# A change to a kernel

A Trainium2 kernel in Tile for eight cores. Each change is traced through the code before it is run; then its result is given, and at the end why.

## The inputs

From the reference program:

~~~python
D_MODEL = 1024
BATCH = 1
SEQ = 512
DEPTH = 1
RWKV_HEAD_DIM = 64
RWKV_HEADS = D_MODEL // (2 * RWKV_HEAD_DIM)
RWKV_WIDTH = RWKV_HEADS * RWKV_HEAD_DIM
DECAY_LORA = 64
ICLR_LORA = 64
GATE_LORA = 128
GN_EPS = 64e-5
N_DIR = 2
DA_HEAD_DIM = 64
DA_HEADS = D_MODEL // (4 * DA_HEAD_DIM)
DA_V_DIM = 2 * DA_HEAD_DIM
DA_QK_WIDTH = DA_HEADS * 2 * DA_HEAD_DIM
DA_V_WIDTH = DA_HEADS * DA_V_DIM
SUBLN_EPS = 1e-5
Q_BLOCK = 128
ROPE_THETA = 500000.0
ROPE_DIM = DA_HEAD_DIM // 4
D_FF = 4 * D_MODEL
PLE_DIM = 256
N_BRANCH = 2
RMS_EPS = 1e-6
RWKV_COLS = 3 * RWKV_WIDTH + N_DIR * DECAY_LORA + N_DIR * ICLR_LORA + GATE_LORA
DA_COLS = 2 * DA_QK_WIDTH + DA_V_WIDTH
GATE_COLS = N_BRANCH * D_MODEL
IN_COLS = RWKV_COLS + DA_COLS + GATE_COLS
kernel_name = "hybrid_rwkv7_diffattn_gated_encoder"
~~~

The reference program's inputs, by name, type and shape, before any split over the cores:

~~~text
x: bfloat16 [1, 512, 1024]
p: bfloat16 [1, 1, 512, 256]
norm_mix: bfloat16 [1, 1024]
w_in: bfloat16 [1, 1024, 5504]
shift_mu_prev: bfloat16 [1, 1920]
shift_mu_next: bfloat16 [1, 1920]
rwkv_w0: bfloat16 [1, 2, 512]
rwkv_w2: bfloat16 [1, 2, 64, 512]
rwkv_a0: bfloat16 [1, 2, 512]
rwkv_a2: bfloat16 [1, 2, 64, 512]
rwkv_g2: bfloat16 [1, 128, 512]
rwkv_k_k: bfloat16 [1, 512]
rwkv_k_a: bfloat16 [1, 512]
rwkv_r_k: bfloat16 [1, 8, 64]
rwkv_ln_w: bfloat16 [1, 512]
rwkv_ln_b: bfloat16 [1, 512]
rwkv_w_o: bfloat16 [1, 512, 1024]
da_lq1: bfloat16 [1, 64]
da_lk1: bfloat16 [1, 64]
da_lq2: bfloat16 [1, 64]
da_lk2: bfloat16 [1, 64]
da_subln_w: bfloat16 [1, 128]
da_w_o: bfloat16 [1, 512, 1024]
w_out: bfloat16 [1, 1024, 1024]
norm_ffn: bfloat16 [1, 1024]
w_ff1: bfloat16 [1, 1024, 4096]
w_ff2: bfloat16 [1, 4096, 1024]
norm_ple: bfloat16 [1, 1024]
w_ple_gate: bfloat16 [1, 1024, 1024]
w_ple_proj: bfloat16 [1, 256, 1024]
norm_final: bfloat16 [1024]
~~~

## The kernel

This version passes the check below. Parts that the changes do not touch are left out, as marked.

~~~python
import math
import numpy as np
import ml_dtypes
from concourse import mybir
import concourse.bass as bass
from concourse.kernels.custom_comms.operand import get_peer_info
from concourse.libnrt import PhysicalAddress, logical_to_physical_core_id
ALU = mybir.AluOpType
AF = mybir.ActivationFunctionType
BF = mybir.dt.bfloat16
F32 = mybir.dt.float32
ALL = ("core_a", "core_b", "hbm")
G8 = [list(range(8))]
def _rid_pnc(logical, arm):
    pa = PhysicalAddress.from_phys(logical_to_physical_core_id(logical, arm.node_id_4))
    return pa.rid, pa.pnc
def input_shard_spec():
    return {
        "x": (None, ALL, None),
        "p": (None, None, ALL, None),
        "rwkv_w0": (None, None, ALL),
        "rwkv_w2": (None, None, None, ALL),
# ... lines 23 to 33 left out
def _consts():
    b16 = ml_dtypes.bfloat16
    ident = np.eye(128, dtype=np.float32)
    part = np.arange(128)
    d, s = part // 64, part % 64
    t = np.arange(64)
    S, T = s[:, None], t[None, :]
    D = d[:, None]
# ... lines 42 to 71 left out
    one = np.ones((128, 128), np.float32)
    pieces = dict(ident=ident, m4=m4, ml=ml, mlt1=mlt1, eye2=eye2, blk=blk, rotT=rot.T, cosT=cosT, sinT=sinT, one=one)
    offs, cur, arrs = {}, 0, []
    for k, a in pieces.items():
# ... lines 76 to 82 left out
    return big, offs, scanm.astype(b16)
def kernel(tc, ins, outs):
    nc = tc.nc
    PE, V, A, P, SP = nc.tensor, nc.vector, nc.scalar, nc.gpsimd, nc.sync
    ds = bass.ds
    pid = nc.partition_id()
    big, offs, scanm_np = _consts()
    big_d = nc.inline_tensor(big)
    scanm_d = nc.inline_tensor(scanm_np)
    CE = math.exp(-0.5)
    with tc.sbuf_pool(name="sb", bufs=1) as sb, tc.psum_pool(name="ps", bufs=1) as pp:
        GROUPS = {
            "s0": ("loA", "hA"), "s1": ("hT", "f2_0"), "s2": ("w_gtb", "w_ff"), "s6": ("w_rw", "w_pg"), "s7": ("w_out", "fin"),
            "b0": ("thw", "lnv", "x1"), "b1": ("lw", "x2"), "b2": ("I_", "x3"), "b4": ("junk", "oo"),
            "d0": ("twd", "dq", "odw", "x1g"), "d1": ("tha", "gw", "n1_sq"), "d2": ("na", "x2g"), "d3": ("kf", "n2_sq"), "d4": ("sqk", "rv", "rn", "sq3"),
            "d5": ("dgk", "x3g"), "d6": ("kT", "mg"), "d7": ("warm", "mb"), "d8": ("prk",), "d10": ("e3", "yo"),
            "d11": ("sgd",), "f0": ("AM", "f1"), "f1": ("PTs", "fR0"), "t1": ("t1", "lno"), "t2": ("t2", "oR"),
            "zu": ("xn", "ZU"), "g0": ("ZR", "f2_1"), "g1": ("ZV", "f2_2"), "gg2": ("Vt", "f2_3"), "wd8": ("w_do", "dgo"), "gg3": ("NBt", "fR2"), "gg4": ("KTt", "fR3"),
        }
        TAGS = {n: g for g, ns in GROUPS.items() for n in ns}
        ROT = {"Xr": 4, "Tmr": 4, "Umr": 4, "pe": 4, "u": 2, "dm": 4}
        def T(name, shape, dt=BF, rot=None):
            if rot:
                return sb.tile(shape, dt, name=name, tag=rot, bufs=ROT[rot])
            return sb.tile(shape, dt, name=name, tag=TAGS.get(name, name))
        def PS(tag, shape=(128, 512), dt=F32):
            return pp.tile(list(shape), dt, name="ps_" + tag, tag=tag, bufs={"r": 5, "o": 3}[tag])
        def nosync(after, before):
            tc.add_manual_dep(after.ins, before.ins.name,
                              mybir.DependencyInfo(mybir.DependencyClass.NoSync, mybir.DependencyReason.DATA), reason="order")
        tanhs = []
        def ld(dst, src, eng=SP):
            return eng.dma_start(out=dst, in_=src)
        def after(later, first):
            tc.add_manual_dep(later.ins, first.ins.name,
                              mybir.DependencyInfo(mybir.DependencyClass.Sync, mybir.DependencyReason.DATA), reason="queue")
            return later
        ET = mybir.EngineType
        with tc.manual_schedule(engines={ET.PE, ET.DVE, ET.Activation, ET.SP}):
            warm = T("warm", [128, 512])
            V.memset(warm[:], 0.0)
            psw = PS("o")
            for i in range(9):
                PE.matmul(psw[:], warm[:, 0:128], warm[:], start=True, stop=True)
            cst = T("cst", [128, big.shape[1]])
            pa = T("pa", [15, 128])
            pa2 = T("pa2", [24, 128])
            pb = T("pb", [15, 64])
            w_rw = T("w_rw", [128, 8, 832])
            w_lora, w_k, w_rv = w_rw[:, :, 0:384], w_rw[:, :, 384:448], w_rw[:, :, 448:576]
            w_qk, w_dv = w_rw[:, :, 576:704], w_rw[:, :, 704:832]
            wv = ins["w_in"][0].rearrange("(k p) f -> p k f", p=128)
            mup, mun = ins["shift_mu_prev"], ins["shift_mu_next"]
            x_own = T("x_own", [64, 1024])
            w2b = T("w2b", [128, 128])
            a2b = T("a2b", [128, 128])
            w2s = T("w2s", [128, 64])
            a2s = T("a2s", [128, 64])
            g2 = T("g2", [128, 64])
            ld(x_own[:], ins["x"][0])
            ld(cst[:, 0:128], big_d[:, 0:128], A)
            ld(pa[0:8, :], ins["norm_mix"][0].rearrange("(a b) -> a b", b=128), A)
            ld(pb[0:3, :], mup[0, 0:1536].rearrange("(a b) -> a b", b=512)[:, ds(pid * 64, 64)])
            ld(pb[3:6, :], mun[0, 0:1536].rearrange("(a b) -> a b", b=512)[:, ds(pid * 64, 64)])
            ld(pb[6:8, :], ins["rwkv_w0"][0])
            ld(pb[8:10, :], ins["rwkv_a0"][0])
            ld(w_lora, wv[:, :, 1536:1920])
            for i, nme in enumerate(("rwkv_k_k", "rwkv_k_a", "rwkv_ln_w", "rwkv_ln_b")):
                ld(pb[10 + i:11 + i, :], ins[nme][0:1, :])
            ld(pb[14:15, :], ins["rwkv_r_k"][0, 0:1, :])
            ld(pa[14:15, :], ins["da_subln_w"][0:1, :])
            ld(w_k, wv[:, :, ds(pid * 64 + 512, 64)])
            ld(w_rv[:, :, 0:64], wv[:, :, ds(pid * 64, 64)])
            ld(pa[8:11, :], mup[0, 1536:1920].rearrange("(a b) -> a b", b=128), P)
            ld(pa[11:14, :], mun[0, 1536:1920].rearrange("(a b) -> a b", b=128), P)
            ld(w2s[:], ins["rwkv_w2"][0].rearrange("d r c -> (d r) c"), P)
            ld(a2s[:], ins["rwkv_a2"][0].rearrange("d r c -> (d r) c"), P)
            C = {k: cst[:, o:o + n] for k, (o, n) in offs.items()}
            ident = C["ident"]
            nhalf = T("nhalf", [128, 4], F32)
            V.memset(nhalf[:], -0.5)
            epsb = T("epsb", [128, 1], F32)
            V.memset(epsb[:], 1e-6)
            dmy = T("dmy", [128, 1], F32)
            neg1 = T("neg1", [128, 1], F32)
            V.memset(neg1[:], -1.0)
            V.memset(w2b[:], 0.0)
            V.memset(a2b[:], 0.0)
            ones = T("ones", [128, 128])
            V.memset(ones[:], 1.0)
            ones32 = T("ones32", [64, 128], F32)
            V.memset(ones32[:], 1.0)
            Pst = T("Pst", [128, 8, 64])
            V.memset(Pst[0:64, 0, :], 0.0)
            V.memset(Pst[64:128, 7, :], 0.0)
            m64 = T("m64", [64, 64])
            V.memset(m64[:], 1.0 / 64)
            m1024 = T("m1024", [128, 128])
            V.memset(m1024[:], 1.0 / 1024)
            m128 = T("m128", [128, 128])
            V.memset(m128[:], 1.0 / 128)
            scanm = T("scanm", [128, 512])
            V.memset(scanm[:], 1.0)
            V.memset(scanm[:, 0::64], 0.0)
            E1 = T("E1", [128, 8, 65])
            V.memset(E1[:, :, 0:1], 1.0)
            V.memset(E1[:, :, 64:65], 1.0)
            def pad(name, M=128):
                u = T(name, [128, 514], rot="u")
                V.memset(u[0:M, 0:1], 0.0)
                V.memset(u[0:M, 513:514], 0.0)
                return u
            u_k, u_rv = pad("u_k", 64), pad("u_rv")
            ss = T("ss", [64, 1], F32)
            rs = T("rs", [64, 1], F32)
            junk = T("junk", [64, 1024])
            A.activation(junk[:], x_own[:], AF.Square, accum_out=ss[:])
            V.tensor_scalar(ss[:], ss[:], 1.0 / 1024, 1e-6, op0=ALU.mult, op1=ALU.add)
            P.tensor_tensor(rs[:], ss[:], nhalf[0:64, 0:1], op=ALU.pow)
            ps = PS("o", (128, 8), BF)
            PE.transpose(ps[:], pa[0:8, :], ident[0:8, 0:8])
            gmix = T("gmix", [128, 8], F32)
            V.tensor_copy(gmix[:], ps[:])
            epsc = T("epsc", [128, 4], F32)
            V.memset(epsc[:, 0:1], 64e-5)
            V.memset(epsc[:, 1:2], 1e-6)
            V.memset(epsc[:, 2:3], 1e-5)
            xn = T("xn", [64, 1024])
            V.tensor_scalar(xn[:], x_own[:], rs[:], None, op0=ALU.mult)
            ps = PS("r", (128, 512), BF)
            for k in range(8):
                PE.transpose(ps[:, k * 64:(k + 1) * 64], xn[:, k * 128:(k + 1) * 128], ident[0:64, 0:64])
            hO = T("hO", [128, 8, 64])
            V.tensor_tensor(hO[:], ps[:].rearrange("p (k f) -> p k f", k=8),
                            gmix[:].unsqueeze(2).to_broadcast([128, 8, 64]), op=ALU.mult)
            hT = T("hT", [128, 8, 512])
            loA = T("loA", [128, 8, 192])
            lo = T("lo", [128, 192])
            with tc.collective(replica_groups=G8, shared_outs=[hT[:], loA[:]], sems=2) as cc:
                r0, r1 = cc.sems
                i0 = cc.remote_dma_broadcast_einops(hT[:], hO[:].rearrange("p k f -> p (k f)"), remote_sem=r0, repeat="R p f -> S p R f")
                ps = PS("r", (128, 192))
                for j in range(3):
                    for k in range(8):
                        PE.matmul(ps[:, j * 64:j * 64 + 64], w_lora[:, k, j * 128:j * 128 + 128], hO[:, k, :],
                                  start=(k == 0), stop=(k == 7))
                lo_ev = A.copy(lo[:], ps[:])
                i1 = cc.remote_dma_broadcast_einops(loA[:], lo[:], remote_sem=r1, repeat="R p f -> S p R f")
                cc.wait_inc(r0, i0, acquire=[hT[:]])
                cc.wait_inc(r1, i1, acquire=[loA[:]])
            hTv = hT[:].rearrange("p r (k t) -> p r k t", k=8)
            loV = loA[:].rearrange("p r (j t) -> p r j t", j=3)
            head = pid // 2
            after(ld(w_rv[:, :, 64:128], wv[:, :, ds(pid * 64 + 1024, 64)]), lo_ev)
            ld(w_qk[:, :, 0:64], wv[:, :, ds(pid * 64 + 1920, 64)])
            ld(w_qk[:, :, 64:128], wv[:, :, ds(pid * 64 + 2432, 64)])
            ld(w_dv, wv[:, :, ds(head * 128 + 2944, 128)])
            ld(cst[:, 128:], big_d[:, 128:])
            ld(g2[:], ins["rwkv_g2"][0])
            w_gtb = T("w_gtb", [128, 8, 1024])
            w_gta = T("w_gta", [128, 8, 1024])
            def wload(name, cols, k=8, src=None):
                t = T(name, [128, k, cols])
                ld(t[:], src)
                return t
            p_own = T("p_own", [64, 256])
            ld(p_own[:], ins["p"][0, 0])
            for i, nme in enumerate(("norm_ffn", "norm_ple")):
                ld(pa2[8 * i:8 + 8 * i, :], ins[nme][0].rearrange("(a b) -> a b", b=128))
            ld(pa2[16:24, :], ins["norm_final"].rearrange("(a b) -> a b", b=128))
            lam4 = T("lam4", [128, 4, 64])
            for i, nme in enumerate(("da_lq1", "da_lk1", "da_lq2", "da_lk2")):
                ld(lam4[:, i, :], ins[nme][0:1, :].to_broadcast([128, 64]))
            for q in range(2):
                ld(w_gtb[:, :, q * 512:(q + 1) * 512], wv[:, :, 4480 + q * 512:4480 + (q + 1) * 512])
            for q in range(2):
                ld(w_gta[:, :, q * 512:(q + 1) * 512], wv[:, :, 3456 + q * 512:3456 + (q + 1) * 512])
            w_pp = wload("w_pp", 1024, 2, src=ins["w_ple_proj"][0].rearrange("(k p) f -> p k f", p=128))
            w_do = wload("w_do", 1024, 4, src=ins["da_w_o"][0].rearrange("(k p) f -> p k f", p=128))
            w_ro = wload("w_ro", 1024, 4, src=ins["rwkv_w_o"][0].rearrange("(k p) f -> p k f", p=128))
            w_out = T("w_out", [128, 8, 1024])
            for q in range(2):
                ld(w_out[:, :, q * 512:(q + 1) * 512],
                   ins["w_out"][0].rearrange("(k p) f -> p k f", p=128)[:, :, q * 512:(q + 1) * 512])
            ps = PS("o", (128, 56), BF)
            PE.transpose(ps[:, 0:15], pa[:], ident[0:15, 0:15])
            PE.transpose(ps[0:64, 40:55], pb[:], ident[0:15, 0:15])
            PE.transpose(ps[64:128, 40:55], pb[:], ident[0:15, 0:15])
            pc = T("pc", [128, 56], F32)
            V.tensor_copy(pc[:, 0:15], ps[:, 0:15])
            V.tensor_copy(pc[:, 40:55], ps[:, 40:55])
            ps = PS("o", (128, 512), BF)
            for k in range(8):
                PE.transpose(ps[:, k * 64:k * 64 + 64], x_own[:, k * 128:k * 128 + 128], ident[0:64, 0:64])
            psw = PS("o")
            for i in range(5):
# ... lines 279 to 281 left out
            MUP = {"wd": 8, "ad": 9, "gd": 10, "r": 40, "k": 41, "v": 42}
            MUN = {"wd": 11, "ad": 12, "gd": 13, "r": 43, "k": 44, "v": 45}
            KK, KA, LNW, LNB, RK, SUB, GF, GP, GO = 50, 51, 52, 53, 54, 14, 0, 8, 16
            c0 = T("c0", [128, 12], F32)
            V.tensor_tensor(c0[:, 0:3], pc[:, 8:11], pc[:, 11:14], op=ALU.add)
            V.tensor_tensor(c0[:, 3:6], pc[:, 40:43], pc[:, 43:46], op=ALU.add)
            V.tensor_scalar(c0[:, 0:6], c0[:, 0:6], -1.0, 1.0, op0=ALU.mult, op1=ALU.add)
            C0 = {"wd": 0, "ad": 1, "gd": 2, "r": 3, "k": 4, "v": 5}
            hp = T("hp", [128, 8], F32)
            for j, base in ((0, 46), (1, 48)):
                V.tensor_scalar(hp[0:64, j:j + 1], pc[0:64, base:base + 1], 0.5, None, op0=ALU.mult)
                V.tensor_scalar(hp[64:128, j:j + 1], pc[64:128, base + 1:base + 2], 0.5, None, op0=ALU.mult)
            V.tensor_scalar(hp[:, 2:3], pc[:, KA:KA + 1], 0.5, None, op0=ALU.mult)
            V.tensor_scalar(hp[:, 3:4], pc[:, KA:KA + 1], -0.5, 1.0, op0=ALU.mult, op1=ALU.add)
            V.tensor_tensor(hp[:, 5:6], pc[:, KK:KK + 1], pc[:, KK:KK + 1], op=ALU.mult)
            V.tensor_scalar(hp[:, 4:5], pc[:, SUB:SUB + 1], 0.8, None, op0=ALU.mult)
            def cols(nm, sl):
                return (c0[sl, C0[nm]:C0[nm] + 1], pc[sl, MUP[nm]:MUP[nm] + 1], pc[sl, MUN[nm]:MUN[nm] + 1])
            def diag3(nm, base=None):
                out = []
                for j, col in enumerate(cols(nm, slice(0, 128))):
                    t = T(f"dg_{nm}{j}", [128, 128])
                    V.tensor_scalar(t[:], (ident if base is None else base[:]), col, None, op0=ALU.mult)
                    out.append(t[:])
                return out
            def diag_dup(nm):
                out = []
                for j, col in enumerate(cols(nm, slice(0, 64))):
                    t = T(f"dg_{nm}{j}", [64, 128])
                    V.tensor_scalar(t[:].rearrange("p (a b) -> p a b", a=2),
                                    ident[0:64, 0:64].unsqueeze(1).to_broadcast([64, 2, 64]), col, None, op0=ALU.mult)
                    out.append(t[:])
                return out
            dg = {"wd": diag3("wd"), "k": diag_dup("k")}
            for d in range(2):
                o = slice(d * 64, d * 64 + 64)
                V.tensor_copy(a2b[o, o], a2s[o, :])
                V.tensor_copy(w2b[o, o], w2s[o, :])
            dg["ad"] = diag3("ad", a2b)
            dg["r"] = diag_dup("r")
            dg["v"] = []
            for j, col in enumerate(cols("v", slice(64, 128))):
                t = T(f"dg_v{j}", [128, 64])
                V.tensor_scalar(t[64:128, :], ident[64:128, 64:128], col, None, op0=ALU.mult)
                dg["v"].append(t[64:128, :])
            dg["gd"] = diag3("gd")
            rkw = T("rkw", [128, 64])
            V.tensor_scalar(rkw[:], ones[:, 0:64], pc[:, RK:RK + 1], None, op0=ALU.mult)
            cen = T("cen", [64, 64])
            V.tensor_tensor(cen[:], ident[0:64, 0:64], m64[:], op=ALU.subtract)
            def proj_mm(ps, w, ks, M=128):
                for k in ks:
                    PE.matmul(ps[0:M, :].rearrange("p (r t) -> p r t", r=8), w[:, k, :], hTv[:, :, k, :],
                              start=(k == 0), stop=(k == 7))
            def shift(u, mats, rows, ps):
                for j, o in enumerate((1, 0, 2)):
                    PE.matmul(ps, mats[j], u[rows, o:o + 512], start=(j == 0), stop=(j == 2))
            def shift_lo(j, mats, tag="r"):
                ps = PS(tag)
                pv = ps[:].rearrange("p (r t) -> p r t", r=8)
                PE.matmul(pv, mats[0], loV[:, :, j, :], start=True, stop=False)
                PE.matmul(pv[:, :, 1:64], mats[1], loV[:, :, j, 0:63], start=False, stop=False)
                PE.matmul(pv[:, 1:8, 0:1], mats[1], loV[:, 0:7, j, 63:64], start=False, stop=False)
                PE.matmul(pv[:, :, 0:63], mats[2], loV[:, :, j, 1:64], start=False, stop=False)
                PE.matmul(pv[:, 0:7, 63:64], mats[2], loV[:, 1:8, j, 0:1], start=False, stop=True)
                return ps
            def ch(t):
                return t[:].rearrange("p (n c) -> p n c", n=8)
            ps_uk = PS("r")
            proj_mm(ps_uk, w_k, range(8), 64)
            A.copy(u_k[0:64, 1:513], ps_uk[0:64, :])
            ps_wd = shift_lo(0, dg["wd"])
            twd = T("twd", [128, 512])
            A.activation(twd[:], ps_wd[:], AF.Tanh)
            ps_k = PS("r")
            shift(u_k, dg["k"], slice(0, 64), ps_k[:])
            ps_z = PS("r")
            PE.matmul(ps_z[0:64, :], w2b[:, 0:64], twd[:], start=True, stop=True)
            PE.matmul(ps_z[64:128, :], w2b[:, 64:128], twd[:, ::-1], start=True, stop=True)
            thw = T("thw", [128, 512], F32)
            A.activation(thw[:], ps_z[:], AF.Tanh, scale=0.5, bias=hp[:, 0:1])
            kT = T("kT", [128, 512])
            V.tensor_copy(kT[:], ps_k[:])
            sqk = T("sqk", [64, 512])
            V.scalar_tensor_tensor(sqk[:], kT[0:64, :], hp[0:64, 5:6], kT[0:64, :], op0=ALU.mult, op1=ALU.mult)
            lw = T("lw", [128, 512], F32)
            V.tensor_scalar(lw[:], thw[:], -0.5 * CE, -0.5 * CE, op0=ALU.mult, op1=ALU.add)
            ps_a = shift_lo(1, dg["ad"])
            tha = T("tha", [128, 512])
            A.activation(tha[:], ps_a[:], AF.Tanh, scale=0.5, bias=hp[:, 1:2])
            ps_rv = PS("r")
            ps4 = PS("o", (128, 4))
            for t4 in range(4):
                PE.matmul(ps4[:, t4:t4 + 1], sqk[:, t4 * 128:t4 * 128 + 128], ones[0:64, 0:1], start=True, stop=True)
            proj_mm(ps_rv, w_rv, range(8))
            rk4 = T("rk4", [128, 4], F32)
            V.tensor_scalar(rk4[:], ps4[:], 1e-24, None, op0=ALU.max)
            rk_pow = P.tensor_tensor(rk4[:], rk4[:], nhalf[:], op=ALU.pow)
            I_ = T("I_", [128, 512], F32)
            V.tensor_tensor_scan(I_[:], scanm[:], lw[:], 0.0, op0=ALU.mult, op1=ALU.add)
            na = T("na", [128, 512])
            V.tensor_scalar(na[:], tha[:], -0.5, -0.5, op0=ALU.mult, op1=ALU.add)
            e3 = T("e3", [128, 512])
            If, Ir = I_[0:64, :], I_[64:128, ::-1]
            A.activation(e3[0:64, :], If, AF.Exp, scale=-1.0)
            A.activation(e3[64:128, :], Ir, AF.Exp, scale=-1.0)
            A.activation(E1[0:64, :, 1:65], If.rearrange("p (n c) -> p n c", n=8), AF.Exp)
            A.activation(E1[64:128, :, 0:64], Ir.rearrange("p (n c) -> p n c", n=8), AF.Exp)
            A.copy(u_rv[:, 1:513], ps_rv[:])
            WC = T("WC", [128, 8], F32)
            A.activation(WC[:], I_[:, 63::64], AF.Exp)
            dgk = T("dgk", [128, 4, 128])
            for t4 in range(4):
                V.tensor_scalar(dgk[:, t4, :], ident, rk4[:, t4:t4 + 1], None, op0=ALU.mult)
            ps_q = PS("o")
            proj_mm(ps_q, w_qk, range(0, 3))
# ... lines 398 to 400 left out
            ZR = T("ZR", [128, 8, 2, 64])
# ... lines 402 to 418 left out
            def quads(h):
                for j in range(4):
                    for lo_, hi in ((0, 64), (64, 128)):
                        yield j, h * 4 + j, lo_, hi, slice(j * 64, j * 64 + 64)
            def each():
                for n in range(8):
                    for d in range(2):
                        yield n, d * 64, d * 64 + 64
            def c4(ap):
                return ap.rearrange("p (n c) -> p n c", n=4)
            def bc(c, n=8):
                return c.unsqueeze(1).to_broadcast([128, n, 64])
            eye = C["eye2"]
            strict, incl = C["m4"][:, 0:64], C["m4"][:, 64:128]
            AB = T("AB", [128, 8, 64])
# ... lines 434 to 444 left out
            def seed(h):
                hs = slice(h * 4, h * 4 + 4)
                pA, pB = pAB[h]
                V.tensor_tensor(AB[:, hs], c4(pA[:]), bc(strict, 4), op=ALU.mult)
                V.tensor_tensor(Tm[:, hs], c4(pB[:]), bc(C["ml"][:, 0:64], 4), op=ALU.mult)
                V.tensor_tensor(Tm[:, hs], Tm[:, hs], bc(eye, 4), op=ALU.add)
                V.transpose(Um[:, hs].rearrange("p n c -> p (n c)"), Tm[:, hs].rearrange("p n c -> p (n c)"))
            seed(0)
# ... lines 453 to 458 left out
            prk = T("prk", [128, 512])
            nosync(P.tensor_scalar(kf[:], tha[:], hp[:, 2:3], hp[:, 3:4], op0=ALU.mult, op1=ALU.add), rk_pow)
            P.tensor_tensor(kd[:], kT[:], kf[:], op=ALU.mult)
            kt_op = P.tensor_tensor(kt[:], kd[:], e3[:], op=ALU.mult)
# ... lines 463 to 468 left out
            AM = T("AM", [128, 8, 3, 64])
            ZV = T("ZV", [128, 8, 2, 64])
# ... lines 471 to 476 left out
            S = {}
            def flat(t):
                return t[:].rearrange("p n c -> p (n c)")
            def f_r():
                for h in hv:
                    P.tensor_tensor(ZR[h, :, 1, :], ch(rT)[h], iv[hv.index(h)], op=ALU.mult)
                P.tensor_tensor(prk[:], rT[:], kd[:], op=ALU.mult)
            def f_q():
                proj_mm(ps_q, w_qk, range(7, 8))
                A.copy(qk[:], ps_q[:])
            def f_rope():
                ps = PS("o")
                PE.matmul(ps[:], C["rotT"], qk[:], start=True, stop=True)
                V.tensor_tensor(t2[:], ps[:], C["sinT"], op=ALU.mult)
                P.tensor_tensor(t1[:], qk[:], C["cosT"], op=ALU.mult)
                P.tensor_tensor(qr[:], t1[0:64, :], t2[0:64, :], op=ALU.add)
                P.tensor_tensor(kr[:], t1[64:128, :], t2[64:128, :], op=ALU.add)
            def f_dv(ks):
                def f():
                    if ks[0] == 0:
                        S["dv"] = PS("o")
                    proj_mm(S["dv"], w_dv, ks)
                    if ks[-1] == 7:
                        A.copy(vdT[:], S["dv"][:])
                return f
            def f_dvt():
                ps = PS("r", (128, 512), BF)
                for tt in range(4):
                    PE.transpose(ps[:, tt * 128:tt * 128 + 128], vdT[:, tt * 128:tt * 128 + 128], ident)
                A.copy(vd[:].rearrange("p a b -> p (a b)"), ps[:])
            def f_am(i, src, idx, mask):
                def f():
                    ps = PS("r")
                    for n, lo_, hi in each():
                        PE.matmul(ps[lo_:hi, n * 64:n * 64 + 64], src[lo_:hi, n * 64:n * 64 + 64], ZR[lo_:hi, n, idx, :],
                                  start=True, stop=True)
                    V.tensor_tensor(AM[:, :, i, :], ch(ps), bc(mask), op=ALU.mult)
                return f
            def f_vt():
                ps = PS("r")
                for n, lo_, hi in each():
                    PE.matmul(ps[lo_:hi, n * 64:n * 64 + 64], vT[:, n * 64:n * 64 + 64], cen[:], start=True, stop=True)
                A.copy(flat(Vt), ps[:])
            def f_tr(dst, src):
                def f():
                    ps = PS("r", (128, 512), BF)
                    for n, lo_, hi in each():
                        PE.transpose(ps[lo_:hi, n * 64:n * 64 + 64], src(n, lo_, hi), ident[lo_:hi, lo_:hi])
                    A.copy(dst, ch(ps))
                return f
            def f_akv():
                ps = PS("r")
                for n, lo_, hi in each():
                    PE.matmul(ps[lo_:hi, n * 64:n * 64 + 64], AM[lo_:hi, n, 1, :], Vt[lo_:hi, n, :], start=True, stop=True)
                A.copy(ZV[:, :, 1, :], ch(ps))
            def f_gd(_):
                S["g"] = shift_lo(2, dg["gd"], "o")
            def f_sgd():
                A.activation(sgd[:], S["g"][:], AF.Tanh, scale=0.5)
                P.tensor_scalar(sgd[:], sgd[:], 0.5, 0.5, op0=ALU.mult, op1=ALU.add)
            def f_g2():
                ps = PS("r")
                PE.matmul(ps[0:64, :], g2[:], sgd[:], start=True, stop=True)
                A.copy(gT[:], ps[0:64, :])
            def f_bon():
                S["b"] = PS("o")
                PE.matmul(S["b"][0:64, :], rkw[:], prk[:], start=True, stop=True)
            def f_bon1():
                V.tensor_tensor(bon[:], S["b"][0:64, :], vT[:], op=ALU.mult)
            def f_bon2():
                V.tensor_scalar(bon[:], bon[:], pc[0:64, LNB:LNB + 1], None, op0=ALU.add)
            def f_bon3():
                b = P.tensor_tensor(bon[:], bon[:], gT[:], op=ALU.mult)
                nosync(b, S["pst"])
                nosync(b, S["dm2"])
                gw = S["gw"] = T("gw", [64, 512])
                V.tensor_scalar(gw[:], gT[:], pc[0:64, LNW:LNW + 1], None, op0=ALU.mult)
            def f_sc(qt):
                def f():
                    S["s", qt] = PS("o")
                    PE.matmul(S["s", qt][:], qr[:, qt * 128:qt * 128 + 128], kr[:], start=True, stop=True)
                return f
            def f_mx(qt):
                def f():
                    mx = S["x", qt] = T(f"mx{qt}", [128, 1], F32)
                    V.reduce_max(mx[:], S["s", qt][:], axis=mybir.AxisListType.X)
                    V.tensor_scalar(mx[:], mx[:], -1.0, None, op0=ALU.mult)
                return f
            def f_ex(qt):
                def f():
                    pe = S["p", qt] = T(f"pe{qt}", [128, 512], rot="pe")
                    sm = S["m", qt] = T(f"sm{qt}", [128, 1], F32)
                    A.activation(pe[:], S["s", qt][:], AF.Exp, bias=S["x", qt][:], accum_out=sm[:])
                return f
            def f_nm(qt, eng=P):
                def f():
                    sm = S["m", qt]
                    V.reciprocal(sm[:], sm[:])
                    dm = S["d", qt] = T(f"dm{qt}", [128, 128], rot="dm")
                    S[f'dm{qt}'] = eng.tensor_scalar(dm[:], ident, sm[:], None, op0=ALU.mult)
                return f
            def f_tp(qt, cp=None):
                def f():
                    ps = PS("r")
                    for kt_ in range(4):
                        PE.matmul(ps[:, kt_ * 128:kt_ * 128 + 128], S["p", qt][:, kt_ * 128:kt_ * 128 + 128], S["d", qt][:],
                                  start=True, stop=True)
                    (cp or A.copy)(PTs[:, :, qt * 128:qt * 128 + 128], ps[:].rearrange("p (a b) -> p a b", a=4))
                return f
            gates = T("gates", [128, 16, 64])
            GS = {}
            def f_gate(w, hf, i0, i1):
                def f():
                    if i0 == 0:
                        GS[hf] = PS("o") if hf else [PS("r", (128, 256)) for _ in range(2)]
                    for i in range(i0, i1):
                        m, k = i // 8, i % 8
                        ps = GS[hf]
                        if not hf:
                            ps, m = ps[m // 4], m % 4
                        c = i // 8 * 128
                        PE.matmul(ps[:, m * 64:m * 64 + 64], w[:, k, c:c + 128], hO[:, k, :], start=(k == 0), stop=(k == 7))
                    if i1 == 64 and hf:
                        f_gt(hf)
                return f
            def f_gt(hf):
                A.activation(gates[:, hf * 8:hf * 8 + 8].rearrange("p m t -> p (m t)"), GS[hf][:], AF.Tanh, scale=0.5)
            pph = T("pph", [128, 512])
            def f_pt():
                ps = PS("o", (128, 128), BF)
                for k in range(2):
                    PE.transpose(ps[:, k * 64:k * 64 + 64], p_own[:, k * 128:k * 128 + 128], ident[0:64, 0:64])
                S["pT"] = T("pT", [128, 128])
                A.copy(S["pT"][:], ps[:])
            def f_pph(ms):
                if ms[0] == 0:
                    S["pp"] = PS("o")
                ps = S["pp"]
                for m in ms:
                    for k in range(2):
                        PE.matmul(ps[:, m * 64:m * 64 + 64], w_pp[:, k, m * 128:m * 128 + 128], S["pT"][:, k * 64:k * 64 + 64],
                                  start=(k == 0), stop=(k == 1))
                if ms[-1] == 7:
                    A.activation(pph[:], ps[:], AF.Copy, scale=0.5)
            def f_sig(h, *steps):
                z = GS[0][h][:]
                for i in steps or (0, 1, 2):
                    if i == 0:
                        A.activation(z, z, AF.Exp, scale=-1.0)
                    elif i == 1:
                        A.activation(z, z, AF.Ln, bias=1.0)
                    else:
                        A.activation(gates[:, h * 4:h * 4 + 4].rearrange("p m t -> p (m t)"), z, AF.Exp, scale=-1.0)
            ls = T("ls", [128, 4], F32)
            lt = T("lt", [128, 2, 64], F32)
            pc2 = T("pc2", [128, 24], F32)
            def f_pc2():
                ps = PS("o", (128, 24), BF)
                PE.transpose(ps[:], pa2[:], ident[0:24, 0:24])
                V.tensor_copy(pc2[:], ps[:])
            def pre_ln():
                A.preload_act_table_set("natural_log_exp_and_others")
            def f_lam():
                nosync(P.tensor_tensor(lt[:], lam4[:, 0::2, :], lam4[:, 1::2, :], op=ALU.mult), kt_op)
                V.reduce_sum(ls[:, 0:2], lt[:], axis=mybir.AxisListType.X)
                A.activation(ls[:, 0:2], ls[:, 0:2], AF.Exp)
                P.tensor_tensor(ls[:, 2:3], ls[:, 1:2], ls[:, 0:1], op=ALU.subtract)
                P.tensor_scalar(ls[:, 3:4], ls[:, 2:3], -0.2, None, op0=ALU.add)
            def gb(i0, i1):
                return f_gate(w_gtb, 1, i0, i1)
            def ga(i0, i1):
                return f_gate(w_gta, 0, i0, i1)
            fills = [
                [lambda: seed(1), f_q],
# ... lines 651 to 661 left out
            def pflat(ap):
                return ap.rearrange("p n c -> p (n c)")
            for li in range(1, 6):
                for h in range(2):
                    Tc = Th[h]
                    X = T(f"X{li}_{h}", [128, 4, 64], rot="Xr")
# ... lines 668 to 679 left out
                    psn = PS("r", (128, 256))
                    PE.matmul(psn[:], ident, pflat(src), start=True, stop=False)
                    for j, n, lo_, hi, cs in quads(h):
                        rhs = X[lo_:hi, j, :] if li < 5 else Uc[lo_:hi, j, :]
# ... lines 684 to 691 left out
            ZU = T("ZU", [128, 8, 2, 64])
# ... lines 693 to 711 left out
            GT = T("GT", [128, 8, 64])
            V.tensor_tensor(GT[:], ch(psg), bc(eye), op=ALU.add)
            psh = PS("r")
            for n, lo_, hi in each():
# ... lines 716 to 719 left out
            H = T("H", [128, 7, 64])
# ... lines 721 to 724 left out
            QT = T("QT", [128, 8, 64])
            def f_qt():
                S["q"] = PS("r")
                for n, lo_, hi in each():
                    PE.matmul(S["q"][lo_:hi, n * 64:n * 64 + 64], ZU[lo_:hi, n, 0, :], AM[lo_:hi, n, 0, :], start=True, stop=True)
            def f_qt2():
                V.tensor_tensor(QT[:], ch(S["q"]), ZR[:, :, 1, :], op=ALU.add)
            oT = T("oT", [128, 512])
            def f_pv(qt):
                if qt == 0:
                    S["o"] = [PS("o", (128, 256)) for _ in range(2)]
                cs = slice(qt * 128, qt * 128 + 128)
                ps = S["o"][qt // 2]
                for kt_ in range(4):
                    PE.matmul(ps[:, cs.start % 256:cs.start % 256 + 128], vd[:, kt_, :], PTs[:, kt_, cs], start=(kt_ == 0), stop=(kt_ == 3))
                if qt % 2:
                    V.tensor_copy(oT[:, cs.start - 128:cs.stop], ps[:])
            w_ff = T("w_ff", [128, 8192])
            w_f1 = w_ff[:, 0:4096].rearrange("p (k f) -> p k f", k=8)
            w_f2 = w_ff[:, 4096:8192].rearrange("p (k f) -> p k f", k=4)
            ld(w_f1, ins["w_ff1"][0].rearrange("(k p) f -> p k f", p=128))
            def f_y(*ns):
                def f():
                    if "y" not in S:
                        S["y"] = PS("r")
                    for n in ns:
                        o = S["y"][0:64, n * 64:n * 64 + 64]
                        PE.matmul(o, ZU[:, n, 1, :], AM[:, n, 0, :], start=True, stop=False)
                        PE.matmul(o, Vt[:, n, :], AM[:, n, 2, :], start=False, stop=False)
                        PE.matmul(o, Pst[:, n, :], QT[:, n, :], start=False, stop=True)
                return f
# ... lines 756 to 765 left out
            for i in range(7):
                if i == 0:
                    ph = psh[:, 0:64]
                else:
                    psh = PS("r", (128, 64))
                    for lo_, hi, n in ((0, 64, i), (64, 128, 7 - i)):
                        PE.matmul(psh[lo_:hi, :], ident[lo_:hi, lo_:hi], H[lo_:hi, i, :], start=True, stop=False)
                        PE.matmul(psh[lo_:hi, :], GT[lo_:hi, n, :], Pse[lo_:hi, i, :], start=False, stop=True)
                    ph = psh[:]
# ... lines 775 to 785 left out
            dq = T("dq", [64, 512])
            A.activation(dq[:], psy[0:64, :], AF.Square)
            f_nm(3, V)()
            f_tp(2, V.tensor_copy)()
# ... lines 790 to 797 left out
            lnv = T("lnv", [64, 512], F32)
            A.activation(lnv[:], ps[0:64, :], AF.Ln, bias=epsc[0:64, 0:1])
            f_pv(3)
            rv = T("rv", [64, 512])
            A.activation(rv[:], lnv[:], AF.Exp, scale=-0.5)
            oR = T("oR", [128, 8, 64])
            yR = T("yR", [64, 8, 64])
            with tc.collective(replica_groups=G8, shared_outs=[oR[:], yR[:]], sems=2) as cc:
                io = cc.remote_dma_broadcast_einops(oR[:], oT[:].rearrange("p (s f) -> p s f", s=8), remote_sem=cc.sems[0], rearrange="R p S f -> S p R f")
                V.tensor_tensor(yo[:], yo[:], rv[:], op=ALU.mult)
                yo_ev = V.tensor_tensor(yo[:], yo[:], bon[:], op=ALU.add)
                iy = cc.remote_dma_broadcast_einops(yR[:], yo[:].rearrange("p (s f) -> p s f", s=8), remote_sem=cc.sems[1], rearrange="R p S f -> S p R f")
                cc.wait_inc(cc.sems[0], io, acquire=[oR[:]])
                cc.wait_inc(cc.sems[1], iy, acquire=[yR[:]])
            ga(0, 32)()
            od = T("od", [128, 4, 64])
            V.scalar_tensor_tensor(od[:], oR[:, 1::2, :], ls[:, 3:4], oR[:, 0::2, :], op0=ALU.mult, op1=ALU.add)
            oq = T("oq", [128, 256])
            odf = od[:].rearrange("p a b -> p (a b)")
# ... lines 817 to 824 left out
            lno = T("lno", [128, 256], F32)
            A.activation(lno[:], ps[:, 0:256], AF.Ln, bias=epsc[:, 2:3])
            f_sig(1, 1)
            rn = T("rn", [128, 256])
            A.activation(rn[:], lno[:], AF.Exp, scale=-0.5)
            f_sig(1, 2)
            f_pph(range(4, 8))
            yP = T("yP", [128, 4, 64])
            V.tensor_copy(yP[0:64], yR[:, 0::2, :])
            yo_ev = V.tensor_copy(yP[64:128], yR[:, 1::2, :])
            after(ld(w_f2, ins["w_ff2"][0].rearrange("(k p) f -> p k f", p=128)), yo_ev)
            odw = T("odw", [128, 256])
            V.tensor_scalar(odw[:], odf, hp[:, 4:5], None, op0=ALU.mult)
            def sc_f1(ks):
                for k in ks:
                    V.tensor_scalar(w_f1[:, k, :], w_f1[:, k, :], pc2[:, GF + k:GF + k + 1], None, op0=ALU.mult)
# ... lines 841 to 853 left out
            for h in range(2):
                ps = PS("r", (128, 256))
                hs = slice(h * 256, h * 256 + 256)
                for m in range(4):
                    for k in range(4):
                        c = (h * 4 + m) * 128
                        PE.matmul(ps[:, m * 64:m * 64 + 64], w_do[:, k, c:c + 128], on[:, k, :], start=(k == 0), stop=(k == 3))
                V.scalar_tensor_tensor(mb[:, hs], gv[:, 512 + h * 256:768 + h * 256], 1.0, ps[:], op0=ALU.add, op1=ALU.mult)
                V.tensor_tensor(mg[:, hs], mg[:, hs], mb[:, hs], op=ALU.add)
            def small_mm(w, rhs):
                ps = PS("r")
                for m in range(8):
                    for k in range(8):
                        PE.matmul(ps[:, m * 64:m * 64 + 64], w[:, k, m * 128:m * 128 + 128], rhs[:, k * 64:k * 64 + 64],
                                  start=(k == 0), stop=(k == 7))
                return ps
            def gcol(c):
                return pc2[:, c:c + 8].unsqueeze(2).to_broadcast([128, 8, 64])
            def bt(t):
                return t[:].unsqueeze(1).to_broadcast([128, 8, 64])
            x1 = T("x1", [128, 512], F32)
            x1g = T("x1g", [128, 512])
            hA = T("hA", [128, 4, 8, 128])
            with tc.collective(replica_groups=G8, shared_outs=[hA[:]], sems=4) as cc:
                incs = []
                pso = [PS("o", (128, 128)) for _ in range(2)]
                def f_wo(ps, q, ks):
                    for m in range(2):
                        c = (q * 2 + m) * 128
                        for k in ks:
                            PE.matmul(ps[:, m * 64:m * 64 + 64], w_out[:, k, c:c + 128], mg[:, k * 64:k * 64 + 64],
                                      start=(m == 0 and k == 0), stop=(m == 1 and k == 7))
                f_wo(pso[0], 0, range(4))
                f_wo(pso[1], 1, range(4))
                for q in range(4):
                    ps = pso[q] if q < 2 else PS("o", (128, 128))
                    hs = slice(q * 128, q * 128 + 128)
                    f_wo(ps, q, range(4, 8) if q < 2 else range(8))
                    x1g_ev = V.scalar_tensor_tensor(x1g[:, hs], ps[:], 0.5, xT[:, hs], op0=ALU.mult, op1=ALU.add)
                    incs.append(cc.remote_dma_broadcast_einops(hA[:, q], x1g[:, hs], remote_sem=cc.sems[q], repeat="R p f -> S p R f"))
                    A.activation(x1[:, hs], ps[:], AF.Copy, scale=0.5)
                for q in range(4):
                    cc.wait_inc(cc.sems[q], incs[q], acquire=[hA[:, q]])
            sc_f1(range(3, 8))
            V.tensor_tensor(x1[:], x1[:], xT[:], op=ALU.add)
            sq1 = T("n1_sq", [128, 512])
            A.activation(sq1[:], x1[:], AF.Square)
            w_pg = T("w_pg", [128, 8, 1024])
            after(ld(w_pg[:], ins["w_ple_gate"][0].rearrange("(k p) f -> p k f", p=128)), x1g_ev)
            hAv = hA[:].rearrange("p h r (k t) -> p h r k t", k=2)
            f1 = T("f1", [128, 4, 512])
            A.activation(dmy[:], epsb[:], AF.Sqrt)
            pf = [PS("r") for m in range(4)]
            for hf in range(4):
# ... lines 908 to 915 left out
            for k in range(8):
                P.tensor_scalar(dgo[:, k, :], ident, pc2[:, GO + k:GO + k + 1], None, op0=ALU.mult)
            def sc_pg(ks):
                for k in ks:
                    V.tensor_scalar(w_pg[:, k, :], w_pg[:, k, :], pc2[:, GP + k:GP + k + 1], None, op0=ALU.mult)
            sc_pg(range(0, 2))
            PCS = [(0, 4), (4, 6), (6, 7), (7, 8)]
            fR = [T(f"fR{i}", [128, 8, (b - a) * 64]) for i, (a, b) in enumerate(PCS)]
            f2 = [T(f"f2_{i}", [128, 8, b - a, 64]) for i, (a, b) in enumerate(PCS)]
            with tc.collective(replica_groups=G8, shared_outs=[t[:] for t in fR], sems=4) as cc:
                incs = []
                for i, (a, b) in enumerate(PCS):
                    for m in range(a, b):
                        if m < 6:
                            sc_pg(range(m + 2, m + 3))
                        if m == 7:
                            cc.wait_inc(cc.sems[0], incs[0], acquire=[fR[0][:]])
                            V.tensor_tensor(fR[0][:, 0:4, :], fR[0][:, 0:4, :], fR[0][:, 4:8, :], op=ALU.add)
                            pl = [PS("o", (128, 256)) for _ in range(2)]
                            for h in range(2):
# ... lines 936 to 942 left out
                        if m == 1:
# ... lines 944 to 946 left out
                            r2 = T("r2", [128, 64], F32)
                            V.tensor_scalar(r2[:], ps1[:], 1e-6, None, op0=ALU.add)
                            V.reciprocal(r2[:], r2[:])
                        if m % 2 or m == 6:
# ... lines 951 to 955 left out
                for i in range(1, 4):
                    cc.wait_inc(cc.sems[i], incs[i], acquire=[fR[i][:]])
            x2g = T("x2g", [128, 512])
            x2 = T("x2", [128, 512], F32)
            x2p = T("x2p", [128, 512])
            sq2 = T("n2_sq", [128, 512])
            def v4(ap):
                return ap.rearrange("p (m t) -> p m t", m=4)
            psx = [PS("o", (128, n)) for n in (256, 128, 128)]
            def f_sum(i):
                a, b = PCS[i]
                ps, o = psx[min(i, 2)], 64 if i == 3 else 0
                n = 8 if i else 4
                for r in range(n):
                    mm = PE.matmul(ps[:, o:o + (b - a) * 64], ident, fR[i][:, r, :], start=(r == 0), stop=(r == n - 1))
                    if r == 0:
                        nosync(mm, f_mm)
            ps2 = PS("r", (128, 64))
            pg = [PS("r", (128, 256)) for _ in range(2)]
            XP = [(0, 4), (4, 6), (6, 8)]
            def f_x2(i):
                a, b = XP[i]
                hs = slice(a * 64, b * 64)
                w = (b - a) * 64
                ts_ = lambda ap: ap.rearrange("p (m t) -> p m t", t=64)
                V.tensor_tensor(ts_(x2[:, hs]), ts_(psx[i][:]), r2[:].unsqueeze(1).to_broadcast([128, b - a, 64]), op=ALU.mult)
                V.tensor_tensor(x2g[:, hs], x2[:, hs], x1[:, hs], op=ALU.add)
                A.activation(sq2[:, hs], x2g[:, hs], AF.Square)
                if i != 1:
                    hp_ = slice(0, 256) if i == 0 else slice(256, 512)
                    P.tensor_tensor(x2p[:, hp_], x2g[:, hp_], pph[:, hp_], op=ALU.add)
            def f_pg(i, mh, ms=range(4)):
                for m in ms:
                    for k in range(*XP[i]):
                        c = (mh * 4 + m) * 128
                        PE.matmul(pg[mh][:, m * 64:m * 64 + 64], w_pg[:, k, c:c + 128], x2g[:, k * 64:k * 64 + 64],
                                  start=(k == 0 and m == 0), stop=(k == 7 and m == 3))
            def f_ms(i):
                for k in range(*XP[i]):
                    PE.matmul(ps2[:], m1024[:], sq2[:, k * 64:k * 64 + 64], start=(k == 0), stop=(k == 7))
# ... lines 996 to 1027 left out
            def trs(ks):
                for k in ks:
                    PE.matmul(pt[k // 4][:, (k % 4) * 128:(k % 4) * 128 + 128], x3[:, k * 64:k * 64 + 64], dgo[:, k, :], start=True, stop=True)
            def ms3(ks):
                for k in ks:
                    PE.matmul(ps3[:, 0:1], sq3[:, k * 64:k * 64 + 64], m1024[:, 0:1], start=(k == 0), stop=(k == 7))
# ... lines 1034 to 1049 left out
            with tc.collective(replica_groups=G8, shared_outs=[fin[:]], sems=5) as cc:
# ... lines 1051 to 1058 left out
                for arm in tc.SwitchCoreId([mybir.EngineType.Pool, mybir.EngineType.SP, mybir.EngineType.Activation], n=512):
                    rank = arm.logical % 8
                    first = arm.logical - rank
                    def place(lg):
                        return PhysicalAddress(arm.pa.node_id, *_rid_pnc(lg, arm))
# ... lines 1064 to 1068 left out
                    else:
                        cc.wait_entry_barrier(synchronizes=[fin[:]])
                        inc = [get_peer_info(place(first + r), arm.pa).peer_dma_mask.bit_count() for r in range(1, 8)]
                        parts = [(0, 0, 3, 4, SP), (0, 3, 7, 0, A), (2, 0, 7, 2, SP), (1, 0, 7, 1, A), (3, 0, 7, 3, SP)]
                        for h, a, b, sem, _ in parts:
                            cc.wait_inc(cc.sems[sem], sum(inc[a:b]), acquire=[fin[:, h, a:b]])
                        for h, a, b, _, eng in parts:
                            eng.dma_start(out=ov[:, h, a + 1:b + 1], in_=fin[:, h, a:b])
~~~

## The check

Each version is built for the chip and then run in the instruction-level simulator with its race detector on. The run must end, and the outputs must be finite and agree with the reference within bounds. A version can fail by a data race, a semaphore race, a deadlock, NaN or inf, wrong values, a read of memory that it has not written, or a refusal by the build. The simulator fills memory that was never written with NaN and refuses most reads of bytes that still belong to an earlier tile. Tile gives a tile its slot at its first write; tiles of one tag take their slots in the order in which the code first writes them, while other ready work may be reordered; a deadlock over slots is found when the kernel is built.

## Change 1, to the kernel above

~~~diff
--- before.py
+++ after.py
@@ -122,7 +122,7 @@
             warm = T("warm", [128, 512])
             V.memset(warm[:], 0.0)
             psw = PS("o")
-            for i in range(9):
+            for i in range(8):
                 PE.matmul(psw[:], warm[:, 0:128], warm[:], start=True, stop=True)
             cst = T("cst", [128, big.shape[1]])
             pa = T("pa", [15, 128])
@@ -141,18 +141,17 @@
             g2 = T("g2", [128, 64])
             ld(x_own[:], ins["x"][0])
             ld(cst[:, 0:128], big_d[:, 0:128], A)
-            ld(pa[0:8, :], ins["norm_mix"][0].rearrange("(a b) -> a b", b=128), A)
+            ld(pa[0:8, :], ins["norm_mix"][0].rearrange("(a b) -> a b", b=128))
+            ld(w_lora, wv[:, :, 1536:1920])
+            ld(w_k, wv[:, :, ds(pid * 64 + 512, 64)])
             ld(pb[0:3, :], mup[0, 0:1536].rearrange("(a b) -> a b", b=512)[:, ds(pid * 64, 64)])
             ld(pb[3:6, :], mun[0, 0:1536].rearrange("(a b) -> a b", b=512)[:, ds(pid * 64, 64)])
             ld(pb[6:8, :], ins["rwkv_w0"][0])
             ld(pb[8:10, :], ins["rwkv_a0"][0])
-            ld(w_lora, wv[:, :, 1536:1920])
             for i, nme in enumerate(("rwkv_k_k", "rwkv_k_a", "rwkv_ln_w", "rwkv_ln_b")):
                 ld(pb[10 + i:11 + i, :], ins[nme][0:1, :])
             ld(pb[14:15, :], ins["rwkv_r_k"][0, 0:1, :])
             ld(pa[14:15, :], ins["da_subln_w"][0:1, :])
-            ld(w_k, wv[:, :, ds(pid * 64 + 512, 64)])
-            ld(w_rv[:, :, 0:64], wv[:, :, ds(pid * 64, 64)])
             ld(pa[8:11, :], mup[0, 1536:1920].rearrange("(a b) -> a b", b=128), P)
             ld(pa[11:14, :], mun[0, 1536:1920].rearrange("(a b) -> a b", b=128), P)
             ld(w2s[:], ins["rwkv_w2"][0].rearrange("d r c -> (d r) c"), P)
@@ -193,12 +192,17 @@
                 V.memset(u[0:M, 513:514], 0.0)
                 return u
             u_k, u_rv = pad("u_k", 64), pad("u_rv")
-            ss = T("ss", [64, 1], F32)
+            ss = T("ss", [64, 2], F32)
             rs = T("rs", [64, 1], F32)
             junk = T("junk", [64, 1024])
-            A.activation(junk[:], x_own[:], AF.Square, accum_out=ss[:])
-            V.tensor_scalar(ss[:], ss[:], 1.0 / 1024, 1e-6, op0=ALU.mult, op1=ALU.add)
-            P.tensor_tensor(rs[:], ss[:], nhalf[0:64, 0:1], op=ALU.pow)
+            A.activation(dmy[:], epsb[:], AF.Sqrt)
+            A.activation(junk[:, 0:512], x_own[:, 0:512], AF.Square, scale=1.0 / 32, accum_out=ss[:, 0:1])
+            V.scalar_tensor_tensor(junk[:, 512:1024], x_own[:, 512:1024], 1.0 / 1024, x_own[:, 512:1024],
+                                   op0=ALU.mult, op1=ALU.mult, accum_out=ss[:, 1:2])
+            V.tensor_scalar(ss[:, 1:2], ss[:, 1:2], 1e-6, None, op0=ALU.add)
+            A.activation(rs[:], ss[:, 0:1], AF.Sqrt, bias=ss[:, 1:2])
+            A.activation(dmy[:], epsb[:], AF.Tanh)
+            V.reciprocal(rs[:], rs[:])
             ps = PS("o", (128, 8), BF)
             PE.transpose(ps[:], pa[0:8, :], ident[0:8, 0:8])
             gmix = T("gmix", [128, 8], F32)
@@ -208,19 +212,22 @@
             V.memset(epsc[:, 1:2], 1e-6)
             V.memset(epsc[:, 2:3], 1e-5)
             xn = T("xn", [64, 1024])
-            V.tensor_scalar(xn[:], x_own[:], rs[:], None, op0=ALU.mult)
-            ps = PS("r", (128, 512), BF)
-            for k in range(8):
-                PE.transpose(ps[:, k * 64:(k + 1) * 64], xn[:, k * 128:(k + 1) * 128], ident[0:64, 0:64])
             hO = T("hO", [128, 8, 64])
-            V.tensor_tensor(hO[:], ps[:].rearrange("p (k f) -> p k f", k=8),
-                            gmix[:].unsqueeze(2).to_broadcast([128, 8, 64]), op=ALU.mult)
-            hT = T("hT", [128, 8, 512])
+            ps = [PS("r", (128, 256), BF) for _ in range(2)]
+            for h in range(2):
+                V.tensor_scalar(xn[:, h * 512:h * 512 + 512], x_own[:, h * 512:h * 512 + 512], rs[:], None, op0=ALU.mult)
+                for k in range(4):
+                    PE.transpose(ps[h][:, k * 64:(k + 1) * 64], xn[:, (h * 4 + k) * 128:(h * 4 + k + 1) * 128], ident[0:64, 0:64])
+            for h in range(2):
+                V.tensor_tensor(hO[:, h * 4:h * 4 + 4, :], ps[h][:].rearrange("p (k f) -> p k f", k=4),
+                                gmix[:, h * 4:h * 4 + 4].unsqueeze(2).to_broadcast([128, 4, 64]), op=ALU.mult)
+            hT = T("hT", [128, 2, 8, 256])
             loA = T("loA", [128, 8, 192])
             lo = T("lo", [128, 192])
-            with tc.collective(replica_groups=G8, shared_outs=[hT[:], loA[:]], sems=2) as cc:
-                r0, r1 = cc.sems
-                i0 = cc.remote_dma_broadcast_einops(hT[:], hO[:].rearrange("p k f -> p (k f)"), remote_sem=r0, repeat="R p f -> S p R f")
+            with tc.collective(replica_groups=G8, shared_outs=[hT[:], loA[:]], sems=3) as cc:
+                r1 = cc.sems[2]
+                i0 = [cc.remote_dma_broadcast_einops(hT[:, h], hO[:, h * 4:h * 4 + 4, :].rearrange("p k f -> p (k f)"), remote_sem=cc.sems[h],
+                                                     repeat="R p f -> S p R f") for h in range(2)]
                 ps = PS("r", (128, 192))
                 for j in range(3):
                     for k in range(8):
@@ -228,12 +235,14 @@
                                   start=(k == 0), stop=(k == 7))
                 lo_ev = A.copy(lo[:], ps[:])
                 i1 = cc.remote_dma_broadcast_einops(loA[:], lo[:], remote_sem=r1, repeat="R p f -> S p R f")
-                cc.wait_inc(r0, i0, acquire=[hT[:]])
+                for h in range(2):
+                    cc.wait_inc(cc.sems[h], i0[h], acquire=[hT[:, h]])
                 cc.wait_inc(r1, i1, acquire=[loA[:]])
-            hTv = hT[:].rearrange("p r (k t) -> p r k t", k=8)
+            hTv = hT[:].rearrange("p h r (k t) -> p h r k t", k=4)
             loV = loA[:].rearrange("p r (j t) -> p r j t", j=3)
             head = pid // 2
-            after(ld(w_rv[:, :, 64:128], wv[:, :, ds(pid * 64 + 1024, 64)]), lo_ev)
+            after(ld(w_rv[:, :, 0:64], wv[:, :, ds(pid * 64, 64)]), lo_ev)
+            ld(w_rv[:, :, 64:128], wv[:, :, ds(pid * 64 + 1024, 64)])
             ld(w_qk[:, :, 0:64], wv[:, :, ds(pid * 64 + 1920, 64)])
             ld(w_qk[:, :, 64:128], wv[:, :, ds(pid * 64 + 2432, 64)])
             ld(w_dv, wv[:, :, ds(head * 128 + 2944, 128)])
@@ -331,7 +340,7 @@
             V.tensor_tensor(cen[:], ident[0:64, 0:64], m64[:], op=ALU.subtract)
             def proj_mm(ps, w, ks, M=128):
                 for k in ks:
-                    PE.matmul(ps[0:M, :].rearrange("p (r t) -> p r t", r=8), w[:, k, :], hTv[:, :, k, :],
+                    PE.matmul(ps[0:M, :].rearrange("p (r t) -> p r t", r=8), w[:, k, :], hTv[:, k // 4, :, k % 4, :],
                               start=(k == 0), stop=(k == 7))
             def shift(u, mats, rows, ps):
                 for j, o in enumerate((1, 0, 2)):
~~~

### Trace

**Step 1. The hunks in order.**
- Warm-up: `range(9)` becomes `range(8)`, into one `o` bank.
- Loads: `pa[0:8]` moves from the Activation queue to SP; `w_lora` and `w_k` move up; the `w_rv[:, :, 0:64]` load leaves this place.
- Norm statistic: `ss` becomes `[64, 2]`; `dmy` is written twice; ScalarE and VectorE each sum one half; Sqrt and reciprocal replace the Pool `pow`.
- Normalised x: `xn` and `hO` are made in halves, through two `r` tiles of (128, 256) bf16 instead of one of (128, 512).
- Gather: `hT` becomes `[128, 2, 8, 256]`; the collective takes three semaphores, and the broadcast of `hO` becomes two.
- Waits, view and loads: two waits for `hT`, a new `hTv`, and both `w_rv` halves after `lo_ev`.
- `proj_mm`: a new index into `hTv`.

**Step 2. Warm-up.** Every product has `start=True, stop=True` into `psw[:]`, and no printed line reads `psw` before it is rebound. One product fewer alters no value.

**Step 3. Moved loads: is anything read before it is written?**
- `pa[0:8]` is read by `PE.transpose(ps[:], pa[0:8, :], ident[0:8, 0:8])`, far below the load. Rows 8 to 13 are loaded on `P` and row 14 on SP; the rows are disjoint.
- `w_lora` is columns 0:384 of `w_rw`, `w_k` is 384:448, and `w_rv` is 448:576. These DMAs write disjoint bytes, so their order does not matter.
- `w_rv[:, :, 0:64]` reappears under `after(ld(...), lo_ev)`. Its first printed reader is `proj_mm(ps_rv, w_rv, range(8))`, later in program order, and the read-after-write is tracked on the tile.

Could SP block for ever on `lo_ev`? It is `A.copy(lo[:], ps[:])`, which needs `w_lora` and `hO`. `w_lora` is loaded earlier on SP. `hO` needs `x_own` (SP, first), `ident` (cst 0:128, Activation queue) and `pa[0:8]` (SP, third). None sits behind the blocked load. The old text already put that wait at this point, on the other half. There is no cycle.

**Step 4. The statistic: values.** ScalarE computes `Square` with `scale=1.0 / 32`, so each term is (x/32)² = x²/1024, and columns 0:512 are summed into `ss[:, 0:1]`. VectorE computes (x · 1/1024) · x over 512:1024 into `ss[:, 1:2]`. Then 1e-6 is added to column 1. `A.activation(rs[:], ss[:, 0:1], AF.Sqrt, bias=ss[:, 1:2])` applies the affine before the function, as the Trainium skill's "ScalarE: Activation LUTs" says, so it gives sqrt(mean + 1e-6). `V.reciprocal` makes it the old power of -0.5. The factor 1/1024 enters exactly once in each half.

**Step 5. The statistic: operands and order.** `accum_out` is new on `V.scalar_tensor_tensor` among the printed lines. Its sum lands in an fp32 column; only the throw-away `junk` is bf16. Both tensor inputs are the same slice of `x_own`, starting in the same quadrant. The accumulator is a second output of the instruction; whether the builder sums with add for this operation is not printed, and the call form is the natural one for a sum.

Do the two engines clash in `junk` or `ss`? Columns 0:512 and 512:1024 are disjoint, and so are the two `ss` columns. The `+1e-6` follows the accumulator on VectorE, and the Sqrt reads both columns; Tile tracks all of these accesses and puts in the waits. The Sqrt's bias is a `[64, 1]` fp32 SBUF operand, which is legal.

Is a column of `ss` read unwritten? Column 0 comes from ScalarE and column 1 from VectorE, on all 64 rows. Both are written before the Sqrt.

**Step 6. `dmy` and the activation tables.** `dmy` is made just before, and `epsb` is filled by `V.memset(epsb[:], 1e-6)` above the new use. Sqrt of 1e-6 and tanh of 1e-6 are finite. The tag `dmy` is in no group, and the later `A.activation(dmy[:], epsb[:], AF.Sqrt)` overwrites the same tile on the same engine. The skill's page on table sets says the back end places a load before each activation that needs one, so these two lines are order hints for speed. The removed Pool `pow` took a dependence on `nhalf` away; `nhalf` is still written for `rk_pow`.

**Step 7. Halves of `xn` and `hO`.** For h=0, `xn[:, 0:512]` is scaled and PE transposes columns 0:128, 128:256, 256:384 and 384:512 into `ps[0]` columns 0, 64, 128 and 192. For h=1, k=0 reads `xn[:, 512:640]` and k=3 reads 896:1024, into `ps[1]`. Each output is 128 partitions by 64 bf16. All runs are even and aligned, so transposed pairs fill whole words.

VectorE order: scale h0, scale h1, then `hO[:, 0:4]` and `hO[:, 4:8]`. PE h0 needs only scale h0, and PE h1 only scale h1, so neither queue waits on the other in a ring.

Slots: tag `r` has five banks. The two transposes take two and the `lo` product a third, with nothing older printed in `r`. No slot is exhausted. `gmix[:, 4:8]` matches blocks 4 to 7 of `hO`.

**Step 8. Does the collective still deliver the bytes that are read?** `hT` holds 2·8·256 = 4096 elements, as 8·512 did: 8192 bytes, so slot `s1` is unchanged. Broadcast h sends `hO[:, h*4:h*4+4, :]` as (p, 256) into `hT[:, h]`, shape (p, 8, 256), with `R p f -> S p R f`. The form is the same as `hA[:, q]` from a 128-wide slice with one semaphore per q.

Semaphores: `cc.sems[0]` and `[1]` serve the halves and `r1 = cc.sems[2]` serves `loA`. Could one wait be met by another transfer's increments? Each broadcast has its own semaphore and its own `i0[h]`, so the sums cannot mix. Each wait acquires exactly `hT[:, h]`; together they cover `hT[:]`.

**Step 9. `hTv`.** The new view is (p, 2, 8, 4, 64). k=0 takes half 0, block 0; k=3 takes half 0, block 3; k=4 takes half 1, block 0; k=7 takes half 1, block 3. In half h, block j is `hO` block 4h+j, so k is k. The operand is (128, 8, 64), against an output view of (M, 8, 64): shapes agree. All printed readers go through `proj_mm`; lines 398 to 400 lie among the `ps_q` products and are left out. `f_gate` reads `hO[:, k, :]`, whose layout is unchanged.

**Step 10. Space.** `ss` grows by four bytes per partition, and nothing else grows in SBUF. In PSUM, `r` and `o` keep their 5 + 3 = 8 banks.

**Step 11. Weighing.** No fault follows from a printed line. The riskiest new access is the split gather, where a semaphore or half could be mixed up. It closes with `remote_sem=cc.sems[h]`, `acquire=[hT[:, h]]` and `hTv[:, k // 4, :, k % 4, :]`. The remaining doubt is the accumulator of `scalar_tensor_tensor`. The forecast is a pass.

Verdict before the run: it passes the check (chance of passing: 86 in 100).

### Result

The version passed the check.

## Why change 1 passed

A near version read memory that it had not written, or went out of bounds:

~~~text
concourse.bass_interp.WorkerFailure: Worker process crashed during simulation: 1 (exit code 1), 2 (exit code 1), 3 (exit code 1), 4 (exit code 1), 5 (exit code 1), 6 (exit code 1), 7 (exit code 1), 8 (exit code 1)
Worker 1 raised RuntimeError: Attempt to read data for sbuf tensor w_rw_126 (id: 11) accessed memory that's partially uninitialized
(The other workers' errors are in this exception's `raised`, and on stderr.)
~~~

From that version to this one:

~~~diff
--- before.py
+++ after.py
@@ -242,5 +242,6 @@
             loV = loA[:].rearrange("p r (j t) -> p r j t", j=3)
             head = pid // 2
-            after(ld(w_rv[:, :, 64:128], wv[:, :, ds(pid * 64 + 1024, 64)]), lo_ev)
+            after(ld(w_rv[:, :, 0:64], wv[:, :, ds(pid * 64, 64)]), lo_ev)
+            ld(w_rv[:, :, 64:128], wv[:, :, ds(pid * 64 + 1024, 64)])
             ld(w_qk[:, :, 0:64], wv[:, :, ds(pid * 64 + 1920, 64)])
             ld(w_qk[:, :, 64:128], wv[:, :, ds(pid * 64 + 2432, 64)])
~~~

The place most likely to break was the first half of `w_rv`. The change removes `ld(w_rv[:, :, 0:64], wv[:, :, ds(pid * 64, 64)])` from the early SP loads, so columns 448:512 of `w_rw` need a new writer. It is `after(ld(w_rv[:, :, 0:64], ...), lo_ev)`, followed by the load of `w_rv[:, :, 64:128]`; both stand before `proj_mm(ps_rv, w_rv, range(8))` in program order, and Tile makes that read wait for both loads.

The near version lacks the 0:64 load and keeps `after` on the 64:128 load. Columns 448:512 were then never written, and the simulator stopped on `w_rw_126` as "partially uninitialized". The message does not name the reader; likely it is `proj_mm(ps_rv, w_rv, ...)`, which takes `w[:, k, :]` over all 128 columns. The rule comes from the check: a version can fail by a read of memory that it has not written.

The other risk, the split gather, holds by code: `hT[:, h]` is filled under `cc.sems[h]`, each `cc.wait_inc` acquires that same half, and `hTv[:, k // 4, :, k % 4, :]` maps k=3 to half 0, block 3 and k=4 to half 1, block 0. Here `wait_inc` holds no engine; the later reads of the acquired half wait.

The trace in hindsight. Step 3 decided it: it finds `w_rv[:, :, 0:64]` again under `after(...)`, ahead of its first printed reader, which is exactly the line whose absence failed the near version. Step 11 nevertheless names the split gather as the riskiest access.

Two points stayed open. Step 5 says of `accum_out` on VectorE "new on `V.scalar_tensor_tensor` among the printed lines", which is true, but its summing was a guess; the passing values support a sum. Step 9 says "All printed readers go through `proj_mm`", and the printed lines agree; lines 398 to 400 are unseen.

One count is false: step 3 calls `pa[0:8]` the third load on SP, but it is the second there, because the `cst` load before it goes to the Activation queue. The argument does not rest on it. The result settles the accumulator in the simulator, and nothing about the chip.

To carry over. When a change moves or deletes a load of one slice of a larger tile, list every column range the later matmul reads and find a writer, ahead of that read, for each range.
